# A change to a kernel

A Trainium2 kernel in Tile. Each change is traced through the code before it is run; then its result is given, and at the end why.

## The inputs

From the reference program:

~~~python
D_MODEL = 1024
BATCH = 1
SEQ = 1024
DEPTH = 1
PLE_DIM = 256
CONV_HEADS = 8
CONV_HEAD_DIM = 64
CONV_WIDTH = CONV_HEADS * CONV_HEAD_DIM
CONV_K = 3
MLA_HEADS = 8
Q_LORA = 256
KV_LORA = 128
QK_NOPE = 64
QK_ROPE = 32
V_HEAD = 64
MLA_WIDTH = MLA_HEADS * V_HEAD
D_MIX = CONV_WIDTH + MLA_WIDTH
D_IN = 3 * CONV_WIDTH + Q_LORA + KV_LORA + QK_ROPE
D_FF = 2816
FFN_CONV_K = 3
Q_BLOCK = 128
ROPE_THETA = 10000.0
EPS = 1e-6
kernel_name = "hybrid_shortconv_mla_convffn_ple"
_first_inputs = setup_inputs
_narrow_inputs = setup_inputs
~~~

The reference program's inputs, by name, type and shape:

~~~text
x: float32 [1, 1024, 1024]
p: float32 [1, 1, 1024, 256]
norm_mix_g: float32 [1, 1024]
w_in: float32 [1, 1024, 1952]
conv_w: float32 [1, 3, 512]
q_norm_g: float32 [1, 256]
w_uq: float32 [1, 256, 768]
kv_norm_g: float32 [1, 128]
w_ukv: float32 [1, 128, 1024]
w_o: float32 [1, 1024, 1024]
norm_ffn_g: float32 [1, 1024]
w_up: float32 [1, 1024, 5632]
ffn_conv_w: float32 [1, 3, 5632]
ffn_conv_b: float32 [1, 5632]
w_down: float32 [1, 2816, 1024]
ple_norm_g: float32 [1, 1024]
w_ple_gate: float32 [1, 1024, 1024]
w_ple_proj: float32 [1, 256, 1024]
final_norm_g: float32 [1024]
~~~

## The kernel

This version passes the check below.

~~~python
from contextlib import ExitStack
import concourse.bass as bass
import concourse.tile as tile
from concourse import mybir
from concourse._compat import with_exitstack
F32 = mybir.dt.float32
FR = mybir.dt.float32r
I32 = mybir.dt.int32
AF = mybir.ActivationFunctionType
ALU = mybir.AluOpType
AX = mybir.AxisListType
P = 128
S = 1024
D = 1024
H = 8
NC_ = D // P
NFF = 22
EPS = 1e-6
SCALE = 96.0 ** -0.5
GROUPS = [4, 4, 4, 4, 3, 3]
POOLW = 256
ACTN = (0, 3, 6)
V_MIX, V_FFN, V_PLE, V_FIN, V_Q, V_KV, V_CW, V_FW, V_FB = 0, 8, 16, 24, 32, 34, 35, 47, 179
NV = 223
U_CONV, U_OC, U_OM, U_UP, U_GATE, U_PROJ = 0, 12, 16, 20, 64, 72
@with_exitstack
def tile_block(ctx, tc, xT, pT, wlat, wun, wdn, wuq, wukv, vecs, cst, out):
    nc = tc.nc
    mm = nc.tensor.matmul
    act = nc.scalar.activation
    tt = nc.vector.tensor_tensor
    ptt = nc.gpsimd.tensor_tensor
    stt = nc.vector.scalar_tensor_tensor
    ctx.enter_context(tc.manual_schedule(engines={mybir.EngineType.PE}))
    def pool(name, side, bufs=1):
        st = ExitStack()
        p = st.enter_context(tc.tile_pool(name=name, bufs=bufs, side=side, reuse_waits="tile"))
        return p, st.close
    const, const_done = pool("const", "left")
    wp, wp_done = pool("wp", "left", 2)
    tmp, tmp_done = pool("tmp", "left", 4)
    ps = ctx.enter_context(tc.tile_pool(name="ps", bufs=2, space=bass.MemoryType.PSUM))
    dram = ctx.enter_context(tc.tile_pool(name="dram", bufs=1, space=bass.MemoryType.DRAM))
    f = lambda t: t.bitcast(F32)
    HALF = [slice(0, 512), slice(512, 1024)]
    tpool = [tmp]
    def ft(dt=F32, shape=None):
        return tpool[0].tile(shape or [P, S], dt, name="tmp")
    def big():
        return ps.tile([P, S], F32, name="big")
    def small():
        return ps.tile([P, 512], F32, name="small", bufs=4)
    def halves(p):
        return [p[:, s] for s in HALF]
    def pieces(acc):
        if isinstance(acc, list):
            return [(acc[i], HALF[i]) for i in range(2)]
        return [(acc, slice(0, S))]
    clock = [0.0]
    later = []
    def defer(us, fn):
        later.append((clock[0] + us, len(later), fn))
    def tick(us):
        clock[0] += us
        while True:
            due = [x for x in later if x[0] <= clock[0]]
            if not due:
                return
            x = min(due)
            later.remove(x)
            x[2]()
    def flush():
        while later:
            x = min(later)
            later.remove(x)
            x[2]()
    vec = const.tile([P, NV], F32, name="vec")
    nc.scalar.dma_start(out=vec, in_=vecs)
    ident = const.tile([P, P], F32, name="ident")
    ones = const.tile([P, 1], F32, name="ones")
    nc.vector.memset(ones, 1.0)
    eps = const.tile([P, 1], F32, name="eps")
    nc.vector.memset(eps, EPS)
    warm = const.tile([P, 1], F32, name="warm")
    act(out=warm, in_=eps, func=AF.Copy)
    onesr = const.tile([P, P], FR, name="onesr")
    nc.vector.memset(f(onesr), 1.0)
    def vc(i):
        return vec[:, i:i + 1]
    def load_raw(src, n=1024, eng=None):
        raw = wp.tile([P, n], F32, name="wraw", bufs=3)
        (eng or nc.sync).dma_start(out=raw, in_=src)
        return raw
    def load_unit(src, n=1024):
        raw = load_raw(src, n)
        wh = wp.tile([P, n], FR, name="whi")
        wl = wp.tile([P, n], FR, name="wlo")
        act(out=wh, in_=raw, func=AF.Copy)
        ptt(out=wl, in0=raw, in1=f(wh), op=ALU.subtract)
        return wh, wl
    def gemm(acc, wh, wl, xh, xl, first, last, sl=HALF):
        hv = acc if isinstance(acc, list) else halves(acc)
        for p, s in zip(hv, sl):
            mm(p, wh, xh[:, s], start=first, stop=False)
        for p, s in zip(hv, sl):
            mm(p, wh, xl[:, s], start=False, stop=False)
        for p, s in zip(hv, sl):
            mm(p, wl, xh[:, s], start=False, stop=last)
        tick(0.00127 * sum(x.stop - x.start for x in sl))
    def blocks(acc, w, base, xh, xl, ks, n):
        for k in ks:
            c = slice((base + k) * P, (base + k) * P + P)
            gemm(acc, w[0][:, c], w[1][:, c], xh[k], xl[k], k == 0, k == n - 1)
    def unit_gemm(u, xh, xl, acc=None):
        w = load_unit(wun[u])
        acc = acc or big()
        blocks(acc, w, 0, xh, xl, range(8), 8)
        return acc
    def rsqrt(y, v, t):
        ts = nc.vector.tensor_scalar
        yi = y.bitcast(I32)
        ts(out=yi, in0=v.bitcast(I32), scalar1=1, scalar2=None, op0=ALU.logical_shift_right)
        ts(out=yi, in0=yi, scalar1=-1.0, scalar2=float(0x5F3759DF), op0=ALU.mult, op1=ALU.add)
        for _ in range(3):
            act(out=t, in_=y, func=AF.Square)
            stt(out=t, in0=t, scalar=-0.5, in1=v, op0=ALU.mult, op1=ALU.mult)
            stt(out=y, in0=t, scalar=1.5, in1=y, op0=ALU.add, op1=ALU.mult)
    def rbc(ss, dim, r, wait, then, gap=0.5, sh=None, sl=None):
        n = ss.shape[1]
        sh = sh or ft(FR)[:, 0:n]
        sl = sl or ft(FR)[:, 0:n]
        nc.vector.tensor_copy(out=sh, in_=ss)
        tt(out=sl, in0=ss, in1=f(sh), op=ALU.subtract)
        q = ft()[:, 0:n]
        parts = [slice(c, min(c + 512, n)) for c in range(0, n, 512)]
        def part(i):
            s = parts[i]
            p = small()[:, 0:s.stop - s.start]
            mm(p, onesr, sh[:, s], start=True, stop=False)
            mm(p, onesr, sl[:, s], start=False, stop=True)
            act(out=ss[:, s], in_=p, func=AF.Identity, scale=1.0 / dim, bias=eps)
            rsqrt(r[:, s], ss[:, s], q[:, s])
            if i + 1 < len(parts):
                defer(gap, lambda: part(i + 1))
            else:
                then(r)
        defer(wait, lambda: part(0))
    def rbc_last(sums, dim, then):
        n = sums[0].shape[1] // P
        p8 = small()
        for t in range(n):
            for i, ss in enumerate(sums):
                mm(p8[:, t:t + 1], ss[:, t * P:t * P + P], ones, start=i == 0, stop=i == len(sums) - 1)
        v, y, t = [const.tile([P, n], F32, name=m) for m in ("rv", "ry", "rt")]
        nc.vector.tensor_scalar(out=v, in0=p8[:, 0:n], scalar1=1.0 / dim, scalar2=EPS, op0=ALU.mult, op1=ALU.add)
        act(out=t, in_=v, func=AF.Sqrt)
        nc.vector.reciprocal(out=y, in_=t)
        stt(out=t, in0=y, scalar=-0.5, in1=y, op0=ALU.mult, op1=ALU.mult)
        tt(out=t, in0=t, in1=v, op=ALU.mult)
        stt(out=y, in0=t, scalar=1.5, in1=y, op0=ALU.add, op1=ALU.mult)
        p = small()[:, 0:n * P]
        for t in range(n):
            mm(p[:, t * P:t * P + P], y[:, t:t + 1].to_broadcast([P, P]), ident, start=True, stop=True)
        then(p)
    def conv3(src, w, bias):
        t = ft()
        if bias is None:
            act(out=t, in_=src, func=AF.Copy, scale=vc(w + 1))
        else:
            act(out=t, in_=src, func=AF.Identity, scale=vc(w + 1), bias=vc(bias))
        stt(out=t[:, 1:S], in0=src[:, 0:S - 1], scalar=vc(w), in1=t[:, 1:S], op0=ALU.mult, op1=ALU.add)
        stt(out=t[:, 0:S - 1], in0=src[:, 1:S], scalar=vc(w + 2), in1=t[:, 0:S - 1], op0=ALU.mult, op1=ALU.add)
        return t
    def split(src, hi, lo, eng=None):
        nc.scalar.copy(out=hi, in_=src)
        (eng or nc.gpsimd).tensor_tensor(out=lo, in0=src, in1=f(hi), op=ALU.subtract)
    def split_gain(x, g, hi, lo):
        act(out=hi, in_=x, func=AF.Copy, scale=g)
        stt(out=lo, in0=x, scalar=g, in1=f(hi), op0=ALU.mult, op1=ALU.subtract)
    def square_acc(ss, x, first, eng=None):
        if first:
            act(out=ss, in_=x, func=AF.Square)
        else:
            q = ft()[:, 0:x.shape[1]]
            act(out=q, in_=x, func=AF.Square)
            (eng or nc.gpsimd).tensor_tensor(out=ss, in0=ss, in1=q, op=ALU.add)
    def times(out_, acc, b):
        for p, s in pieces(acc):
            tt(out=out_[:, s], in0=p, in1=b[:, s], op=ALU.mult)
    latp, lat_done = pool("latp", "left")
    hp, h_done = pool("hp", "right")
    rawp, raw_done = pool("rawp", "right")
    qh = [latp.tile([P, S], FR, name=f"qh{i}") for i in range(2)]
    ql = [latp.tile([P, S], FR, name=f"ql{i}") for i in range(2)]
    kvh = latp.tile([P, S], FR, name="kvh")
    kvl = latp.tile([P, S], FR, name="kvl")
    T = latp.tile([P, S], F32, name="ropet")
    kth = [latp.tile([P, S], FR, name=f"kth{i}") for i in range(3)]
    ktl = [latp.tile([P, S], FR, name=f"ktl{i}") for i in range(3)]
    hh = [hp.tile([P, S], FR, name=f"hh{c}") for c in range(NC_)]
    hl = [hp.tile([P, S], FR, name=f"hl{c}") for c in range(NC_)]
    ss = rawp.tile([P, S], F32, name="ss")
    pq = [big(), big()]
    pkv = [small(), small()]
    pkr = [small(), small()]
    for c in range(NC_):
        raw = load_raw(wlat[c], 448)
        x = ft()
        if c == 0:
            for s in HALF:
                nc.sync.dma_start(out=x[:, s], in_=xT[c][:, s])
        else:
            nc.sync.dma_start(out=x, in_=xT[c])
        if c == 1:
            nc.sync.dma_start(out=ident, in_=cst[:, S:S + P])
        wh = wp.tile([P, 512], FR, name="whi")
        wl = wp.tile([P, 384], FR, name="wlo")
        nc.vector.tensor_copy(out=wh[:, 0:384], in_=raw[:, 0:384])
        nc.vector.tensor_copy(out=wh[:, 448:512], in_=raw[:, 384:448])
        if c == 0:
            for s in HALF:
                nc.vector.tensor_scalar(out=hh[c][:, s], in0=x[:, s], scalar1=vc(V_MIX), scalar2=None, op0=ALU.mult)
            for s in HALF:
                stt(out=hl[c][:, s], in0=x[:, s], scalar=vc(V_MIX), in1=f(hh[c])[:, s], op0=ALU.mult, op1=ALU.subtract)
        else:
            split_gain(x, vc(V_MIX + c), hh[c], hl[c])
        tt(out=wl, in0=raw[:, 0:384], in1=f(wh)[:, 0:384], op=ALU.subtract)
        tt(out=wh[:, 384:448], in0=raw[:, 384:448], in1=f(wh)[:, 448:512], op=ALU.subtract)
        square_acc(ss, x, c == 0)
        a, z = c == 0, c == NC_ - 1
        gemm(pq[0], wh[:, 0:128], wl[:, 0:128], hh[c], hl[c], a, z)
        gemm(pq[1], wh[:, 128:256], wl[:, 128:256], hh[c], hl[c], a, z)
        gemm(pkv, wh[:, 256:384], wl[:, 256:384], hh[c], hl[c], a, z)
        for h in range(2):
            mm(pkr[h], wh[:, 384:512], hh[c][:, HALF[h]], start=a, stop=False)
        for h in range(2):
            mm(pkr[h], wh[:, 384:512], hl[c][:, HALF[h]], start=False, stop=z)
        tick(0.87)
    nc.sync.dma_start(out=T, in_=cst[:, 0:S])
    rawq = [rawp.tile([P, S], F32, name=f"rawq{i}") for i in range(2)]
    rawkv = rawp.tile([P, S], F32, name="rawkv")
    rawkr = rawp.tile([P, S], F32, name="rawkr")
    nc.vector.tensor_copy(out=rawq[0], in_=pq[0])
    nc.scalar.copy(out=rawq[1], in_=pq[1])
    krt = ft()
    for h in range(2):
        s = HALF[h]
        nc.scalar.copy(out=rawkv[:, s], in_=pkv[h])
        nc.scalar.copy(out=krt[64:128, s], in_=pkr[h][0:64])
        tt(out=rawkr[64:128, s], in0=pkr[h][64:128], in1=krt[64:128, s], op=ALU.add)
    def lat_norm(rows, dim, g, his, los):
        for i, t in enumerate(rows):
            square_acc(ss, t, i == 0)
        def then(r):
            for i, t in enumerate(rows):
                stt(out=t, in0=t, scalar=vc(g + i), in1=r, op0=ALU.mult, op1=ALU.mult)
                split(t, his[i], los[i])
        r = rawp.tile([P, S], F32, name="rbc")
        defer(14.0, lambda: rbc(ss, dim, r, 6.0, then, sh=kth[1], sl=kth[2]))
    r1 = [None]
    def lat_q():
        for t in rawq:
            ptt(out=t, in0=t, in1=r1[0], op=ALU.mult)
        lat_norm(rawq, 256, V_Q, qh, ql)
    def lat_kv():
        ptt(out=rawkv, in0=rawkv, in1=r1[0], op=ALU.mult)
        lat_norm([rawkv], 128, V_KV, [kvh], [kvl])
    def k_split(b, r, c, src):
        act(out=kth[b][r, c], in_=src, func=AF.Copy, scale=SCALE)
        stt(out=ktl[b][r, c], in0=src, scalar=SCALE, in1=f(kth[b])[r, c], op0=ALU.mult, op1=ALU.subtract)
    def lat_kr():
        tt(out=rawkr[64:128], in0=rawkr[64:128], in1=r1[0][64:128], op=ALU.mult)
        tt(out=rawkr[64:128], in0=rawkr[64:128], in1=T[64:128], op=ALU.mult)
        sw = ft()
        nc.scalar.copy(out=sw[64:96], in_=rawkr[96:128])
        nc.scalar.copy(out=sw[96:128], in_=rawkr[64:96])
        tt(out=sw[64:128], in0=sw[64:128], in1=rawkr[64:128], op=ALU.add)
        k_split(0, slice(64, 128), slice(0, S), sw[64:128])
        for i in range(1, 3):
            nc.vector.tensor_copy(out=kth[i][64:128], in_=f(kth[0])[64:128])
            nc.vector.tensor_copy(out=ktl[i][64:128], in_=f(ktl[0])[64:128])
    def set_r1(r):
        r1[0] = r
        defer(10, lat_q)
        defer(42, lat_kv)
        defer(80, lat_kr)
    rbc(ss, D, hp.tile([P, S], F32, name="rbc"), 6.0, set_r1)
    ycp, yc_done = pool("ycp", "left")
    yh, yl = [], []
    for b in range(4):
        pc = unit_gemm(U_CONV + 3 * b, hh, hl)
        t0 = ft()
        times(t0, pc, r1[0])
        pg = unit_gemm(U_CONV + 3 * b + 1, hh, hl)
        ptt(out=t0, in0=t0, in1=r1[0], op=ALU.mult)
        tt(out=t0, in0=pg, in1=t0, op=ALU.mult)
        t1 = conv3(t0, V_CW + 3 * b, None)
        ptt(out=t1, in0=t1, in1=r1[0], op=ALU.mult)
        pb = unit_gemm(U_CONV + 3 * b + 2, hh, hl)
        tt(out=t1, in0=pb, in1=t1, op=ALU.mult)
        a = ycp.tile([P, S], FR, name=f"ych{b}")
        z = ycp.tile([P, S], FR, name=f"ycl{b}")
        split(t1, a, z)
        yh.append(a)
        yl.append(z)
    flush()
    raw_done()
    h_done()
    yp, y_done = pool("yp", "right")
    atp, at_done = pool("atp", "right")
    YH = [yp.tile([P, S], FR, name=f"ymh{i}") for i in range(4)]
    YL = [yp.tile([P, S], FR, name=f"yml{i}") for i in range(4)]
    V = [atp.tile([P, H, P], FR, name=f"v{k}") for k in range(8)]
    kwh = atp.tile([P, 512], FR, name="kwh")
    kwl = atp.tile([P, 512], FR, name="kwl")
    raw = load_raw(wukv)
    vwh = atp.tile([P, 512], FR, name="vwh")
    vwl = atp.tile([P, 512], FR, name="vwl")
    nc.scalar.copy(out=vwh, in_=raw[:, 512:1024])
    ptt(out=vwl, in0=raw[:, 512:1024], in1=f(vwh), op=ALU.subtract)
    nc.scalar.copy(out=kwh, in_=raw[:, 0:512])
    ptt(out=kwl, in0=raw[:, 0:512], in1=f(kwh), op=ALU.subtract)
    def v_chunk(k):
        c = slice(k * P, k * P + P)
        p = small()
        mm(p, kvh[:, c], vwh, start=True, stop=False)
        mm(p, kvh[:, c], vwl, start=False, stop=False)
        mm(p, kvl[:, c], vwh, start=False, stop=True)
        p3 = p.rearrange("p (h v) -> p h v", v=64)
        nc.scalar.copy(out=V[k][:, :, 0:64], in_=p3)
        tt(out=V[k][:, :, 64:128], in0=p3, in1=f(V[k])[:, :, 0:64], op=ALU.subtract)
        tick(0.65)
    def k_pair(h, n):
        p = small()
        c = slice(h * 64, h * 64 + P)
        gemm([p], kwh[:, c], kwl[:, c], kvh, kvl, True, True, [HALF[n]])
        for i in range(2):
            k_split((h + i) % 3, slice(0, 64), HALF[n], p[i * 64:i * 64 + 64])
    uq = [None]
    def q_head(h, n):
        if h % 2 == 0 and n == 0:
            uq[0] = load_unit(wuq[h // 2], 512)
        if n == 0:
            qT[h] = [atp.tile([P, S], FR, name=m, bufs=2) for m in ("qth", "qtl")]
        p = small()
        s = HALF[n]
        wh, wl = uq[0]
        for k in range(2):
            c = slice(k * 256 + (h % 2) * P, k * 256 + (h % 2) * P + P)
            gemm([p], wh[:, c], wl[:, c], qh[k], ql[k], k == 0, k == 1, [s])
        q = ft()[:, 0:512]
        tt(out=q, in0=p, in1=T[:, s], op=ALU.mult)
        split(q, qT[h][0][:, s], qT[h][1][:, s])
    qT = {}
    x1d = dram.tile([NC_, P, S], F32, name="x1d")
    oc = {}
    ow = {}
    def out_conv(d, ks):
        if d % 2 == 0 and ks[0] == 0:
            ow[d // 2] = load_unit(wun[U_OC + d // 2])
        if d not in oc:
            oc[d] = [small(), small()] if d == 7 else big()
        blocks(oc[d], ow[d // 2], d % 2 * 4, yh, yl, ks, 4)
        if ks[-1] == 3:
            x = ft()
            nc.sync.dma_start(out=x, in_=xT[d])
            for p, s in pieces(oc[d]):
                tt(out=x[:, s], in0=p, in1=x[:, s], op=ALU.add)
            nc.sync.dma_start(out=x1d[d], in_=x)
    NT = 8 * H
    E_ = {}
    PT = {}
    def scores(i):
        h = i // 8
        c = slice(i % 8 * P, i % 8 * P + P)
        qa, qz = qT[h]
        ka, kz = kth[h % 3], ktl[h % 3]
        p = big()
        for s in HALF:
            mm(p[:, s], qa[:, c], ka[:, s], start=True, stop=False)
        for s in HALF:
            mm(p[:, s], qa[:, c], kz[:, s], start=False, stop=False)
        for s in HALF:
            mm(p[:, s], qz[:, c], ka[:, s], start=False, stop=True)
        m = const.tile([P, 1], F32, name="mx", bufs=4)
        su = const.tile([P, 1], F32, name="sm", bufs=4)
        nc.vector.tensor_reduce(m, p, AX.X, ALU.max, negate=True)
        e = ft()
        act(out=e, in_=p, func=AF.Exp, bias=m, accum_out=su)
        nc.vector.reciprocal(out=su, in_=su)
        w = S - POOLW
        if i % 8 in ACTN:
            act(out=e[:, 0:w], in_=e[:, 0:w], func=AF.Copy, scale=su)
        else:
            nc.vector.tensor_scalar(out=e[:, 0:w], in0=e[:, 0:w], scalar1=su, scalar2=None, op0=ALU.mult)
        if POOLW:
            nc.gpsimd.tensor_scalar(out=e[:, w:S], in0=e[:, w:S], scalar1=su, scalar2=None, op0=ALU.mult)
        E_[i] = e
        tick(1.3)
    def transposes(i):
        if i % 2 == 0:
            PT[i // 2] = (ptp.tile([P, 8, 256], FR, name="pth"), ptp.tile([P, 8, 256], FR, name="ptl"))
        pth, ptl = PT[i // 2]
        e = E_.pop(i)
        qs = slice(i % 2 * P, i % 2 * P + P)
        for g in range(2):
            t = small().rearrange("p (k q) -> p k q", q=P)
            for k in range(4):
                nc.tensor.transpose(t[:, k, :], e[:, (g * 4 + k) * P:(g * 4 + k) * P + P], ident)
            ks = slice(g * 4, g * 4 + 4)
            nc.scalar.copy(out=pth[:, ks, qs], in_=t)
            tt(out=ptl[:, ks, qs], in0=t, in1=f(pth)[:, ks, qs], op=ALU.subtract)
        tick(0.87)
    def values(j):
        h = j // 4
        pth, ptl = PT.pop(j)
        o = small()[:, 0:256]
        for k in range(8):
            if k < 7:
                mm(o, V[k][:, h, :], pth[:, k, :], start=k == 0, stop=False)
            mm(o[0:64], V[k][:, h, 0:64], ptl[:, k, :], start=False, stop=False)
        mm(o, V[7][:, h, :], pth[:, 7, :], start=False, stop=True)
        b = slice(h % 2 * 64, h % 2 * 64 + 64)
        c = slice(j % 4 * 256, j % 4 * 256 + 256)
        y = yp.tile([P, 256], F32, name="yt", bufs=3)
        nc.scalar.copy(out=y[b], in_=o[64:128])
        tt(out=y[b], in0=o[0:64], in1=y[b], op=ALU.add)
        nc.gpsimd.tensor_copy(out=YH[h // 2][b, c], in_=y[b])
        ptt(out=YL[h // 2][b, c], in0=y[b], in1=f(YH[h // 2])[b, c], op=ALU.subtract)
        tick(1.75)
    out_conv(0, [0, 1, 2])
    out_conv(1, [0, 1, 2])
    for k in range(2):
        v_chunk(k)
        out_conv(k, [3])
    for d in range(2, NC_):
        if d == 7:
            scores(0)
        out_conv(d, [0, 1, 2, 3])
        if d == 7:
            scores(1)
        v_chunk(d)
        if d in (3, 4):
            k_pair(0, d - 3)
        if d in (4, 5):
            q_head(0, d - 4)
    yc_done()
    ptp, pt_done = pool("ptp", "left", 2)
    for i in range(NT):
        h = i // 8
        if i + 2 < NT:
            scores(i + 2)
        transposes(i)
        if i % 2 == 0 and i >= 2:
            values(i // 2 - 1)
        if i % 8 in (0, 1) and h % 2 == 1 and h < H - 1:
            k_pair(h + 1, i % 8)
        if i % 8 in (2, 4) and h < H - 1:
            q_head(h + 1, i % 8 // 2 - 1)
    at_done()
    pt_done()
    lat_done()
    xp, x_done = pool("xp", "left")
    x1 = [xp.tile([P, S], F32, name=f"x{c}") for c in range(NC_)]
    for d in range(NC_):
        nc.sync.dma_start(out=x1[d], in_=x1d[d])
    accs = {}
    ws = {}
    def out_mla(d, ks):
        if d % 2 == 0 and ks[0] == 0:
            ws[d // 2] = load_unit(wun[U_OM + d // 2])
        if d not in accs:
            accs[d] = [small(), small()] if d == 2 else big()
        blocks(accs[d], ws[d // 2], d % 2 * 4, YH, YL, ks, 4)
    out_mla(0, [0, 1, 2])
    out_mla(1, [0, 1, 2])
    values(NT // 2 - 1)
    out_mla(2, [0, 1, 2])
    ss = xp.tile([P, S], F32, name="ss")
    hh = [xp.tile([P, S], FR, name=f"hh{c}") for c in range(NC_)]
    hl = [xp.tile([P, S], FR, name=f"hl{c}") for c in range(NC_)]
    for d in range(NC_):
        out_mla(d, [3] if d < 3 else [0, 1, 2, 3])
        for p, s in pieces(accs[d]):
            tt(out=x1[d][:, s], in0=p, in1=x1[d][:, s], op=ALU.add)
        split_gain(x1[d], vc(V_FFN + d), hh[d], hl[d])
        square_acc(ss, x1[d], d == 0)
    y_done()
    gp, g_done = pool("gp", "right", 6)
    tmpb, tmpb_done = pool("tmpb", "right", 4)
    tpools = [tmp, tmpb]
    cnt = [0]
    r2 = [None]
    pend = []
    def ff_evac(c, j, acc, ab):
        a = ft()
        times(a, acc, r2[0])
        ab.append(conv3(a, V_FW + 3 * (2 * c + j), V_FB + 2 * c + j))
        if j == 0:
            act(out=ab[0], in_=ab[0], func=AF.Silu)
        else:
            g, u = ab
            tt(out=g, in0=g, in1=u, op=ALU.mult)
            a = gp.tile([P, S], FR, name="guh")
            z = gp.tile([P, S], FR, name="gul")
            split(g, a, z)
            done[c] = (a, z)
    def ff_chunk(c):
        ab = []
        tpool[0] = tmpb if c % 2 else tmp
        for j in range(2):
            acc = unit_gemm(U_UP + 2 * c + j, hh, hl, [small(), small()] if c == 1 and j == 0 else None)
            if r2[0] is None:
                pend.append((c, j, acc, ab))
            else:
                ff_evac(c, j, acc, ab)
    def set_r2(r):
        r2[0] = r
        while pend:
            ff_evac(*pend.pop(0))
    ph, wj = [], []
    def prep(src, lst):
        raw = load_raw(src)
        pair = (gp.tile([P, S], FR, name="guh"), gp.tile([P, S], FR, name="gul"))
        split(raw, *pair, nc.vector)
        lst.append(pair)
    done = {}
    rbc(ss, D, xp.tile([P, S], F32, name="rbc"), 9.0, set_r2)
    nxt = 0
    col = 0
    c0 = 0
    for g, n in enumerate(GROUPS):
        last = g == len(GROUPS) - 1
        ahead = c0 + n + 1 if g < len(GROUPS) - 2 else NFF
        while nxt < ahead:
            ff_chunk(nxt)
            nxt += 1
        for d in range(NC_):
            if last and d in (0, 1, 3):
                prep(*[(pT[0], ph), (pT[1], ph), None, (wun[U_PROJ], wj)][d])
            if d % 2 == 0:
                w = load_unit(wdn[:, col:col + 2 * n * P], 2 * n * P)
                col += 2 * n * P
            p = big()
            blocks(p, w, d % 2 * n, [done[c0 + k][0] for k in range(n)], [done[c0 + k][1] for k in range(n)], range(n), n)
            tt(out=x1[d], in0=p, in1=x1[d], op=ALU.add)
            if last:
                if d == 0:
                    ss = xp.tile([P, S], F32, name="ss")
                    hh, hl = [], []
                hh.append(xp.tile([P, S], FR, name=f"hh{d}"))
                hl.append(xp.tile([P, S], FR, name=f"hl{d}"))
                split_gain(x1[d], vc(V_PLE + d), hh[d], hl[d])
                square_acc(ss, x1[d], d == 0)
        c0 += n
    prep(wun[U_PROJ + 1], wj)
    r3 = [None]
    gate_pend = []
    last_sq = []
    PARTS = [(0, 512), (512, 768), (768, 1024)]
    sf = [xp.tile([P, b - a], F32, name=f"sf{i}") for i, (a, b) in enumerate(PARTS)]
    def gate_evac(i, d, pg, pj):
        a, b = PARTS[i]
        s = slice(a, b)
        g = ft()[:, 0:b - a]
        tt(out=g, in0=pg, in1=r3[0][:, s], op=ALU.mult)
        act(out=g, in_=g, func=AF.Sigmoid)
        if b == S and d == NC_ - 1:
            act(out=warm, in_=g[:, 0:1], func=AF.Sqrt)
        z = ft()[:, 0:b - a]
        tt(out=z, in0=pj, in1=g, op=ALU.mult)
        tt(out=x1[d][:, s], in0=x1[d][:, s], in1=z, op=ALU.add)
        if b == S and d == NC_ - 1:
            tt(out=z, in0=x1[d][:, s], in1=x1[d][:, s], op=ALU.mult)
            last_sq.append(z)
        else:
            square_acc(sf[i], x1[d][:, s], d == 0, nc.vector)
        if b == S and d in (0, 1, 4):
            act(out=x1[d][:, s], in_=x1[d][:, s], func=AF.Copy, scale=vc(V_FIN + d))
    def set_r3(r):
        r3[0] = r
        while gate_pend:
            gate_evac(*gate_pend.pop(0))
    def final(i):
        a, b = PARTS[i]
        def put(d, o, r):
            stt(out=o, in0=x1[d][:, a:b], scalar=vc(V_FIN + d), in1=r, op0=ALU.mult, op1=ALU.mult)
        def put_late(d, r):
            o = x1[d][:, a:b]
            put(d, o, r)
            nc.sync.dma_start(out=out[d][:, a:b], in_=o)
        def run(r):
            if b < S:
                for d in range(NC_):
                    defer(9.0 + 2.0 * d, lambda d=d: put_late(d, r))
                return
            tpool[0] = tmpb
            rs = ft()[:, 0:b - a]
            nc.scalar.copy(out=rs, in_=r)
            for i, (d0, d1) in enumerate(((2, 3), (0, 5), (1, 6), (4, 7))):
                tpool[0] = tmp if i < 3 else tmpb
                o = ft(F32, [P, 2, b - a])
                for j, d in enumerate((d0, d1)):
                    if d in (0, 1, 4):
                        ptt(out=o[:, j], in0=x1[d][:, a:b], in1=rs, op=ALU.mult)
                    else:
                        put(d, o[:, j], r)
                eng = nc.scalar if i % 2 else nc.sync
                eng.dma_start(out=out[d0:d1 + 1:d1 - d0, :, a:b].rearrange("d p t -> p d t"), in_=o)
        return run
    rbc(ss, D, xp.tile([P, S], F32, name="rbc"), 8.0, set_r3)
    for i, (a, b) in enumerate(PARTS):
        s = slice(a, b)
        for d in range(NC_):
            w = load_unit(wun[U_GATE + d])
            if i == 0 and d in (2, 3):
                pg, pj = small(), small()
            elif i == 0:
                p = big()
                pg, pj = p[:, 0:512], p[:, 512:1024]
            else:
                p = small()
                pg, pj = p[:, 0:256], p[:, 256:512]
            for k in range(2):
                c = slice((d % 4 * 2 + k) * P, (d % 4 * 2 + k) * P + P)
                gemm([pj], wj[d // 4][0][:, c], wj[d // 4][1][:, c], ph[k][0], ph[k][1], k == 0, k == 1, [s])
            for k in range(NC_):
                c = slice(k * P, k * P + P)
                gemm([pg], w[0][:, c], w[1][:, c], hh[k], hl[k], k == 0, k == NC_ - 1, [s])
            if r3[0] is None:
                gate_pend.append((i, d, pg, pj))
            else:
                gate_evac(i, d, pg, pj)
        if b < S:
            rbc(sf[i], D, xp.tile([P, b - a], F32, name="rf"), 5.0, final(i))
        else:
            rbc_last([sf[i]] + last_sq, D, final(i))
    flush()
    tmpb_done()
    g_done()
    x_done()
    tmp_done()
    wp_done()
    const_done()
def _constants():
    import numpy as np
    dim = 32
    pos = np.arange(S, dtype=np.float32)
    inv = (np.float32(10000.0) ** (-np.arange(0, dim, 2, dtype=np.float32) / np.float32(dim))).astype(np.float32)
    ang = pos[None, :] * inv[:, None]
    cos, sin = np.cos(ang), np.sin(ang)
    c = np.zeros((P, S + P), np.float32)
    c[0:64, 0:S] = 1.0
    c[64:80, 0:S] = cos
    c[80:96, 0:S] = cos
    c[96:112, 0:S] = -sin
    c[112:128, 0:S] = sin
    c[:, S:] = np.eye(P, dtype=np.float32)
    return c
def kernel(**inputs):
    import numpy as np
    import concourse.bacc as bacc
    from concourse.bass_utils import run_bass_kernel_spmd
    a = {k: np.asarray(v) for k, v in inputs.items()}
    cat = np.concatenate
    def chunks(w):
        return w.reshape(-1, P, w.shape[1])
    def unit(w):
        return np.ascontiguousarray(chunks(w).transpose(1, 0, 2)).reshape(P, -1)
    def units_dk(w, per):
        k, n = w.shape[0] // P, w.shape[1] // P
        t = w.reshape(k, P, n // per, per, P).transpose(2, 1, 3, 0, 4)
        return [t[i].reshape(P, -1) for i in range(n // per)]
    w_in, w_o, w_up, w_dn = a["w_in"][0], a["w_o"][0], a["w_up"][0], a["w_down"][0]
    us = []
    for b in range(4):
        for o in (0, 1024, 512):
            us.append(unit(w_in[:, o + b * P:o + b * P + P]))
    us += units_dk(w_o[0:512], 2)
    us += units_dk(w_o[512:1024], 2)
    for c in range(NFF):
        for o in (0, NFF * P):
            us.append(unit(w_up[:, o + c * P:o + c * P + P]))
    dn = []
    c0 = 0
    for n in GROUPS:
        dn += units_dk(w_dn[c0 * P:(c0 + n) * P], 2)
        c0 += n
    for d in range(NC_):
        us.append(unit(a["w_ple_gate"][0][:, d * P:d * P + P]))
    us += units_dk(a["w_ple_proj"][0], 4)
    def swap(w):
        return cat([w[..., 16:32], w[..., 0:16]], -1)
    kr = w_in[:, 1920:1952]
    wlat = cat([w_in[:, 1536:1952], swap(kr)], 1).reshape(NC_, P, 448)
    uq = a["w_uq"][0].reshape(2, P, H, 96)
    uq = cat([uq, swap(uq[..., 64:96])], -1)
    uq = uq.reshape(2, P, 4, 256).transpose(2, 1, 0, 3).reshape(4, P, 512)
    ukv = a["w_ukv"][0].reshape(P, H, 2, 64).transpose(0, 2, 1, 3).reshape(P, 1024)
    def col(v):
        return v.reshape(-1, P).T
    def convw(w):
        n = w.shape[1] // P
        return w.reshape(3, n, P).transpose(2, 1, 0)
    fw = convw(a["ffn_conv_w"][0]).reshape(P, 2, NFF, 3).transpose(0, 2, 1, 3).reshape(P, -1)
    fb = col(a["ffn_conv_b"][0]).reshape(P, 2, NFF).transpose(0, 2, 1).reshape(P, -1)
    vecs = cat([col(a["norm_mix_g"][0]), col(a["norm_ffn_g"][0]), col(a["ple_norm_g"][0]),
                col(a["final_norm_g"]), col(a["q_norm_g"][0]), col(a["kv_norm_g"][0]),
                convw(a["conv_w"][0]).reshape(P, -1), fw, fb], 1)
    arrs = {
        "xT": a["x"][0].T.reshape(NC_, P, S),
        "pT": a["p"][0, 0].T.reshape(2, P, S),
        "wlat": wlat,
        "wun": np.stack(us),
        "wdn": cat(dn, 1),
        "wuq": uq,
        "wukv": ukv,
        "vecs": vecs,
        "cst": _constants(),
    }
    nc = bacc.Bacc("TRN2", target_bir_lowering=False, num_devices=1, dynamic_dma_scratch_size=1024)
    arrays, args = {}, []
    for k, v in arrs.items():
        v = np.ascontiguousarray(v)
        assert v.dtype == np.float32
        arrays[f"in_{k}_dram"] = v
        args.append(nc.dram_tensor(f"in_{k}_dram", v.shape, F32, kind="ExternalInput").ap())
    args.append(nc.dram_tensor("out_0_dram", (NC_, P, S), F32, kind="ExternalOutput").ap())
    with tile.TileContext(nc, schedule_with_timeline_sim=True) as tc:
        tile_block(tc, *args)
    r = run_bass_kernel_spmd(nc, [arrays], core_ids=[0])
    o = r.results[0]["out_0_dram"]
    return np.ascontiguousarray(o.reshape(D, S).T).reshape(1, S, D)
~~~

## The check

Each version is built for the chip and then run in the instruction-level simulator with its race detector on. The run must end, and the outputs must be finite and agree with the reference within bounds. A version can fail by a data race, a semaphore race, a deadlock, NaN or inf, wrong values, a read of memory that it has not written, or a refusal by the build. The simulator fills memory that was never written with NaN and refuses most reads of bytes that still belong to an earlier tile. Tile gives a tile its slot at its first write; tiles of one tag take their slots in the order in which the code first writes them, while other ready work may be reordered; a deadlock over slots is found when the kernel is built.

## Change 1, to the kernel above

~~~diff
--- before.py
+++ after.py
@@ -17,7 +17,7 @@
 NFF = 22
 EPS = 1e-6
 SCALE = 96.0 ** -0.5
-GROUPS = [4, 4, 4, 4, 3, 3]
+DGROUPS = [3, 3, 3, 2]
 POOLW = 256
 ACTN = (0, 3, 6)
 V_MIX, V_FFN, V_PLE, V_FIN, V_Q, V_KV, V_CW, V_FW, V_FB = 0, 8, 16, 24, 32, 34, 35, 47, 179
@@ -39,7 +39,9 @@
     const, const_done = pool("const", "left")
     wp, wp_done = pool("wp", "left", 2)
     tmp, tmp_done = pool("tmp", "left", 4)
-    ps = ctx.enter_context(tc.tile_pool(name="ps", bufs=2, space=bass.MemoryType.PSUM))
+    pst = ExitStack()
+    ps = pst.enter_context(tc.tile_pool(name="ps", bufs=2, space=bass.MemoryType.PSUM, reuse_waits="tile"))
+    ps_done = pst.close
     dram = ctx.enter_context(tc.tile_pool(name="dram", bufs=1, space=bass.MemoryType.DRAM))
     f = lambda t: t.bitcast(F32)
     HALF = [slice(0, 512), slice(512, 1024)]
@@ -48,8 +50,9 @@
         return tpool[0].tile(shape or [P, S], dt, name="tmp")
     def big():
         return ps.tile([P, S], F32, name="big")
+    smallf = [lambda: ps.tile([P, 512], F32, name="small", bufs=4)]
     def small():
-        return ps.tile([P, 512], F32, name="small", bufs=4)
+        return smallf[0]()
     def halves(p):
         return [p[:, s] for s in HALF]
     def pieces(acc):
@@ -98,14 +101,14 @@
         act(out=wh, in_=raw, func=AF.Copy)
         ptt(out=wl, in0=raw, in1=f(wh), op=ALU.subtract)
         return wh, wl
-    def gemm(acc, wh, wl, xh, xl, first, last, sl=HALF):
+    def gemm(acc, wh, wl, xh, xl, first, last, sl=HALF, more=False):
         hv = acc if isinstance(acc, list) else halves(acc)
         for p, s in zip(hv, sl):
-            mm(p, wh, xh[:, s], start=first, stop=False)
+            mm(p, wh, xh[:, s], start=first, stop=False, skip_group_check=more)
         for p, s in zip(hv, sl):
-            mm(p, wh, xl[:, s], start=False, stop=False)
+            mm(p, wh, xl[:, s], start=False, stop=False, skip_group_check=more)
         for p, s in zip(hv, sl):
-            mm(p, wl, xh[:, s], start=False, stop=last)
+            mm(p, wl, xh[:, s], start=False, stop=last, skip_group_check=more)
         tick(0.00127 * sum(x.stop - x.start for x in sl))
     def blocks(acc, w, base, xh, xl, ks, n):
         for k in ks:
@@ -460,10 +463,13 @@
     at_done()
     pt_done()
     lat_done()
-    xp, x_done = pool("xp", "left")
-    x1 = [xp.tile([P, S], F32, name=f"x{c}") for c in range(NC_)]
+    xt, xt_done = pool("xt", "left", 9)
+    sp, s_done = pool("sp", "left")
+    plp, pl_done = pool("plp", "left")
+    x1 = [xt.tile([P, S], F32, name="xt") for c in range(NC_)]
     for d in range(NC_):
         nc.sync.dma_start(out=x1[d], in_=x1d[d])
+    x2d = dram.tile([NC_, P, S], F32, name="x2d")
     accs = {}
     ws = {}
     def out_mla(d, ks):
@@ -476,89 +482,259 @@
     out_mla(1, [0, 1, 2])
     values(NT // 2 - 1)
     out_mla(2, [0, 1, 2])
-    ss = xp.tile([P, S], F32, name="ss")
-    hh = [xp.tile([P, S], FR, name=f"hh{c}") for c in range(NC_)]
-    hl = [xp.tile([P, S], FR, name=f"hl{c}") for c in range(NC_)]
+    ss = ft()
+    ph = []
     for d in range(NC_):
         out_mla(d, [3] if d < 3 else [0, 1, 2, 3])
         for p, s in pieces(accs[d]):
             tt(out=x1[d][:, s], in0=p, in1=x1[d][:, s], op=ALU.add)
-        split_gain(x1[d], vc(V_FFN + d), hh[d], hl[d])
         square_acc(ss, x1[d], d == 0)
+        nc.sync.dma_start(out=x2d[d], in_=x1[d])
+        if d in (3, 4):
+            raw = load_raw(pT[d - 3])
+            ph.append((plp.tile([P, S], FR, name=f"pth{d}"), plp.tile([P, S], FR, name=f"ptl{d}")))
+            split(raw, *ph[-1])
     y_done()
-    gp, g_done = pool("gp", "right", 6)
-    tmpb, tmpb_done = pool("tmpb", "right", 4)
-    tpools = [tmp, tmpb]
-    cnt = [0]
-    r2 = [None]
-    pend = []
-    def ff_evac(c, j, acc, ab):
-        a = ft()
-        times(a, acc, r2[0])
-        ab.append(conv3(a, V_FW + 3 * (2 * c + j), V_FB + 2 * c + j))
-        if j == 0:
-            act(out=ab[0], in_=ab[0], func=AF.Silu)
-        else:
-            g, u = ab
-            tt(out=g, in0=g, in1=u, op=ALU.mult)
-            a = gp.tile([P, S], FR, name="guh")
-            z = gp.tile([P, S], FR, name="gul")
-            split(g, a, z)
-            done[c] = (a, z)
-    def ff_chunk(c):
-        ab = []
-        tpool[0] = tmpb if c % 2 else tmp
-        for j in range(2):
-            acc = unit_gemm(U_UP + 2 * c + j, hh, hl, [small(), small()] if c == 1 and j == 0 else None)
-            if r2[0] is None:
-                pend.append((c, j, acc, ab))
+    ps_done()
+    pb = ctx.enter_context(tc.tile_pool(name="pb", bufs=8, space=bass.MemoryType.PSUM, reuse_waits="tile"))
+    def bank():
+        return pb.tile([P, 512], F32, name="bk")
+    smallf[0] = bank
+    T1S, T2S = HALF
+    def moving(y1, y2, one, two):
+        b = {}
+        def put(name, src, mk, n):
+            h, z = mk(), mk()
+            nc.scalar.copy(out=h, in_=src)
+            tt(out=z, in0=src, in1=f(h), op=ALU.subtract)
+            if n == 1:
+                b[name[0]] = (h, z)
             else:
-                ff_evac(c, j, acc, ab)
-    def set_r2(r):
-        r2[0] = r
-        while pend:
-            ff_evac(*pend.pop(0))
-    ph, wj = [], []
-    def prep(src, lst):
-        raw = load_raw(src)
-        pair = (gp.tile([P, S], FR, name="guh"), gp.tile([P, S], FR, name="gul"))
-        split(raw, *pair, nc.vector)
-        lst.append(pair)
-    done = {}
-    rbc(ss, D, xp.tile([P, S], F32, name="rbc"), 9.0, set_r2)
-    nxt = 0
+                for m, s in zip(name, HALF):
+                    b[m] = (h[:, s], z[:, s])
+        put(["b11"], y1[:, T1S], one, 1)
+        put(["b21", "b22"], y2, two, 2)
+        sub = ALU.subtract
+        tt(out=y1[:, T1S], in0=y1[:, T2S], in1=y1[:, T1S], op=sub)
+        tt(out=y1[:, T2S], in0=y2[:, T2S], in1=y1[:, T2S], op=sub)
+        put(["t1", "t3"], y1, two, 2)
+        tt(out=y2[:, T2S], in0=y2[:, T2S], in1=y1[:, T1S], op=sub)
+        tt(out=y2[:, T1S], in0=y2[:, T1S], in1=y2[:, T2S], op=sub)
+        put(["t4", "t2"], y2, two, 2)
+        return b
+    def stationary(g, u, n, mid, mk):
+        lo, hi = slice(0, n), slice(n, 2 * n)
+        a = {}
+        def put(names, src, h, z, eng):
+            nc.scalar.copy(out=h, in_=src)
+            eng.tensor_tensor(out=z, in0=src, in1=f(h), op=ALU.subtract)
+            for i, m in enumerate(names):
+                c = slice(i * n, i * n + n)
+                a[m] = (h[:, c], z[:, c])
+        w2 = lambda m: wp.tile([P, 2 * n], FR, name=m)
+        put(["a11", "a12"], g, w2("whi"), w2("wlo"), nc.vector)
+        s14, s23 = mk("s14"), mk("s23")
+        tt(out=s14[:, lo], in0=u[:, lo], in1=u[:, hi], op=ALU.add)
+        tt(out=s23[:, lo], in0=s14[:, lo], in1=g[:, lo], op=ALU.subtract)
+        tt(out=s14[:, hi], in0=g[:, hi], in1=s23[:, lo], op=ALU.subtract)
+        put(["s1", "s4"], s14, mid(2), mid(2), nc.vector)
+        tt(out=s23[:, hi], in0=g[:, lo], in1=u[:, lo], op=ALU.subtract)
+        put(["s2", "s3"], s23, mid(2), mid(2), nc.vector)
+        put(["a22"], u[:, hi], mid(1), mid(1), nc.gpsimd)
+        return a
+    FULL = [slice(0, 512)]
+    TERMS = {1: ("a11", "b11"), 2: ("a12", "b21"), 3: ("s4", "b22"), 4: ("a22", "t4"),
+             5: ("s1", "t1"), 6: ("s2", "t2"), 7: ("s3", "t3")}
+    BANK = {1: 0, 2: 0, 6: 1, 7: 1, 4: 1, 5: 2, 3: 2}
+    FIRST = (1, 6, 5)
+    class Unit:
+        def __init__(self, a, bs, read):
+            self.a, self.bs, self.read, self.banks = a, bs, read, {}
+        def step(self, i):
+            m = BANK[i]
+            if i in FIRST:
+                self.banks[m] = bank()
+            p = self.banks[m]
+            wh, wl = self.a[TERMS[i][0]]
+            n = len(self.bs)
+            for k, b in enumerate(self.bs):
+                c = slice(k * P, k * P + P)
+                xh, xl = b[TERMS[i][1]]
+                gemm([p], wh[:, c], wl[:, c], xh, xl, i in FIRST and k == 0, k == n - 1, FULL, i not in FIRST)
+            self.read(i, p)
+    held = [None]
+    def run(unit):
+        for i in (1, 6, 5, 2, 7, 3):
+            unit.step(i)
+            if i == 1 and held[0]:
+                held[0].step(4)
+        held[0] = unit
+    def run_last():
+        held[0].step(4)
+        held[0] = None
+    bxp, bx_done = pool("bx", "right")
+    pjd = dram.tile([NC_, P, S], F32, name="pjd")
+    gud = dram.tile([NFF, P, S], F32, name="gud")
+    hf = []
+    b1 = lambda: bxp.tile([P, 512], FR, name="b1", bufs=24)
+    b2 = lambda: bxp.tile([P, S], FR, name="b2", bufs=8)
+    bt = lambda: xt.tile([P, S], FR, name="xt")
+    def up_moving(r):
+        sub = ALU.subtract
+        bs = [{} for _ in range(4)]
+        def put(src, h, z):
+            nc.scalar.copy(out=h, in_=src)
+            tt(out=z, in0=src, in1=f(h), op=sub)
+            return h, z
+        def norm(c):
+            stt(out=x1[c], in0=x1[c], scalar=vc(V_FFN + c), in1=r, op0=ALU.mult, op1=ALU.mult)
+        for k in range(4):
+            norm(k)
+            bs[k]["b11"] = put(x1[k][:, T1S], b1(), b1())
+        for k in range(4):
+            tt(out=x1[k][:, T1S], in0=x1[k][:, T2S], in1=x1[k][:, T1S], op=sub)
+            bs[k]["t1"] = put(x1[k][:, T1S], b1(), b1())
+        for k in range(4):
+            norm(k + 4)
+            h, z = put(x1[k + 4], b2(), b2())
+            for m, s in zip(("b21", "b22"), HALF):
+                bs[k][m] = (h[:, s], z[:, s])
+        for k in range(4):
+            tt(out=x1[k][:, T2S], in0=x1[k + 4][:, T2S], in1=x1[k][:, T2S], op=sub)
+            bs[k]["t3"] = put(x1[k][:, T2S], b1(), b1())
+        for k in range(4):
+            y1, y2 = x1[k], x1[k + 4]
+            tt(out=y2[:, T2S], in0=y2[:, T2S], in1=y1[:, T1S], op=sub)
+            tt(out=y2[:, T1S], in0=y2[:, T1S], in1=y2[:, T2S], op=sub)
+        for k in range(4):
+            h, z = put(x1[k + 4], bt(), bt())
+            for m, s in zip(("t4", "t2"), HALF):
+                bs[k][m] = (h[:, s], z[:, s])
+        hf.extend(bs)
+    rbc(ss, D, plp.tile([P, S], F32, name="rbc"), 9.0, up_moving)
+    for d in range(NC_):
+        if d % 4 == 0:
+            wj = load_unit(wun[U_PROJ + d // 4])
+        acc = [bank(), bank()]
+        for k in range(2):
+            c = slice((d % 4 * 2 + k) * P, (d % 4 * 2 + k) * P + P)
+            gemm(acc, wj[0][:, c], wj[1][:, c], ph[k][0], ph[k][1], k == 0, k == 1)
+        t = ft()
+        for p, s in pieces(acc):
+            nc.scalar.copy(out=t[:, s], in_=p)
+        nc.sync.dma_start(out=pjd[d], in_=t)
+    pl_done()
+    tmpb, tmpb_done = pool("tmpb", "left", 4)
+    def up_unit(c):
+        raws = [load_raw(wun[U_UP + 2 * c + j]) for j in range(2)]
+        mid = lambda n: sp.tile([P, n * 512], FR, name=f"wm{n}", bufs=6 if n == 2 else 4)
+        a = stationary(raws[0], raws[1], 512, mid, lambda m: sp.tile([P, S], F32, name=m))
+        ag, au = tmp.tile([P, S], F32, name="tmp"), tmp.tile([P, S], F32, name="tmp")
+        add = lambda o, p, q: tt(out=o, in0=p, in1=q, op=ALU.add)
+        out_ = []
+        def read(i, p):
+            g1, g2, u1, u2 = ag[:, T1S], ag[:, T2S], au[:, T1S], au[:, T2S]
+            if i == 1:
+                nc.scalar.copy(out=u1, in_=p)
+            elif i == 6:
+                add(g2, p, u1)
+            elif i == 5:
+                add(u2, p, u1)
+            elif i == 2:
+                nc.scalar.copy(out=g1, in_=p)
+            elif i == 7:
+                add(u2, p, u2)
+            elif i == 3:
+                add(g2, p, g2)
+                tpool[0] = tmpb
+                t = conv3(ag, V_FW + 6 * c, V_FB + 2 * c)
+                act(out=t, in_=t, func=AF.Silu)
+                out_.append(t)
+            else:
+                add(u1, p, u1)
+                tpool[0] = tmpb
+                t = conv3(au, V_FW + 6 * c + 3, V_FB + 2 * c + 1)
+                tt(out=t, in0=out_[0], in1=t, op=ALU.mult)
+                nc.sync.dma_start(out=gud[c], in_=t)
+        return Unit(a, hf, read)
+    pair = [up_unit(0), up_unit(1)]
+    for i in (1, 5, 2, 3, 6, 7, 4):
+        for unit in pair:
+            unit.step(i)
+    for c in range(2, NFF):
+        run(up_unit(c))
+    run_last()
+    tmpb_done()
+    s_done()
+    xt_done()
+    bx_done()
+    tpool[0] = tmp
+    xp, x_done = pool("xp", "left")
+    x1 = [xp.tile([P, S], F32, name=f"x{c}") for c in range(NC_)]
+    for d in range(NC_):
+        nc.sync.dma_start(out=x1[d], in_=x2d[d])
+    g1s = [xp.tile([P, 512], F32, name=f"g{j}") for j in range(4)]
+    sp, s_done = pool("sq", "left")
+    bxp, bx_done = pool("by", "right")
+    e1 = lambda: bxp.tile([P, 512], FR, name="e1", bufs=8)
+    e2 = lambda: bxp.tile([P, S], FR, name="e2", bufs=21)
+    def group_moving(pairs):
+        bs = []
+        for q in pairs:
+            y = [tmp.tile([P, S], F32, name="tmp") for _ in range(2)]
+            for j in range(2):
+                nc.sync.dma_start(out=y[j], in_=gud[2 * q + j])
+            bs.append(moving(y[0], y[1], e1, e2))
+        return bs
+    def down_unit(col, pairs, bs, j, gi):
+        n = len(pairs) * P
+        raws = []
+        for i in range(2):
+            raws.append(load_raw(wdn[:, col + 2 * n * i:col + 2 * n * i + 2 * n], 2 * n))
+        mid = lambda m: sp.tile([P, m * n], FR, name=f"wm{m}", bufs=6 if m == 2 else 4)
+        a = stationary(raws[0], raws[1], n, mid, lambda m: sp.tile([P, 2 * n], F32, name=m))
+        xa, xb = x1[2 * j], x1[2 * j + 1]
+        def add(o, p):
+            tt(out=o, in0=p, in1=o, op=ALU.add)
+        def read(i, p):
+            if i == 1:
+                if gi == 0:
+                    nc.scalar.copy(out=g1s[j], in_=p)
+                else:
+                    add(g1s[j], p)
+            else:
+                add({2: xa[:, T1S], 6: xa[:, T2S], 5: xb[:, T2S], 7: xb[:, T2S], 3: xa[:, T2S], 4: xb[:, T1S]}[i], p)
+            if gi == len(DGROUPS) - 1:
+                if i == 1:
+                    for o in (xa[:, T2S], xb[:, T1S], xb[:, T2S]):
+                        tt(out=o, in0=o, in1=g1s[j], op=ALU.add)
+                if i == 4:
+                    for d in (2 * j, 2 * j + 1):
+                        hh.append(e2())
+                        hl.append(e2())
+                        split_gain(x1[d], vc(V_PLE + d), hh[d], hl[d])
+                        square_acc(ss, x1[d], d == 0)
+        return Unit(a, bs, read)
+    hh, hl = [], []
+    ss = xp.tile([P, S], F32, name="ss")
     col = 0
-    c0 = 0
-    for g, n in enumerate(GROUPS):
-        last = g == len(GROUPS) - 1
-        ahead = c0 + n + 1 if g < len(GROUPS) - 2 else NFF
-        while nxt < ahead:
-            ff_chunk(nxt)
-            nxt += 1
-        for d in range(NC_):
-            if last and d in (0, 1, 3):
-                prep(*[(pT[0], ph), (pT[1], ph), None, (wun[U_PROJ], wj)][d])
-            if d % 2 == 0:
-                w = load_unit(wdn[:, col:col + 2 * n * P], 2 * n * P)
-                col += 2 * n * P
-            p = big()
-            blocks(p, w, d % 2 * n, [done[c0 + k][0] for k in range(n)], [done[c0 + k][1] for k in range(n)], range(n), n)
-            tt(out=x1[d], in0=p, in1=x1[d], op=ALU.add)
-            if last:
-                if d == 0:
-                    ss = xp.tile([P, S], F32, name="ss")
-                    hh, hl = [], []
-                hh.append(xp.tile([P, S], FR, name=f"hh{d}"))
-                hl.append(xp.tile([P, S], FR, name=f"hl{d}"))
-                split_gain(x1[d], vc(V_PLE + d), hh[d], hl[d])
-                square_acc(ss, x1[d], d == 0)
-        c0 += n
-    prep(wun[U_PROJ + 1], wj)
+    q0 = 0
+    for gi, n in enumerate(DGROUPS):
+        bs = group_moving(range(q0, q0 + n))
+        for j in range(4):
+            run(down_unit(col, range(q0, q0 + n), bs, j, gi))
+            col += 4 * n * P
+        q0 += n
+    run_last()
+    s_done()
+    tl, tl_done = pool("tl", "left")
+    tmpb, tmpb_done = pool("tmpb", "left", 3)
     r3 = [None]
     gate_pend = []
     last_sq = []
     PARTS = [(0, 512), (512, 768), (768, 1024)]
-    sf = [xp.tile([P, b - a], F32, name=f"sf{i}") for i, (a, b) in enumerate(PARTS)]
+    sf = [tl.tile([P, b - a], F32, name=f"sf{i}") for i, (a, b) in enumerate(PARTS)]
+    pjs = {}
     def gate_evac(i, d, pg, pj):
         a, b = PARTS[i]
         s = slice(a, b)
@@ -608,22 +784,14 @@
                 eng = nc.scalar if i % 2 else nc.sync
                 eng.dma_start(out=out[d0:d1 + 1:d1 - d0, :, a:b].rearrange("d p t -> p d t"), in_=o)
         return run
-    rbc(ss, D, xp.tile([P, S], F32, name="rbc"), 8.0, set_r3)
+    rbc(ss, D, tl.tile([P, S], F32, name="rbc"), 8.0, set_r3)
     for i, (a, b) in enumerate(PARTS):
         s = slice(a, b)
         for d in range(NC_):
             w = load_unit(wun[U_GATE + d])
-            if i == 0 and d in (2, 3):
-                pg, pj = small(), small()
-            elif i == 0:
-                p = big()
-                pg, pj = p[:, 0:512], p[:, 512:1024]
-            else:
-                p = small()
-                pg, pj = p[:, 0:256], p[:, 256:512]
-            for k in range(2):
-                c = slice((d % 4 * 2 + k) * P, (d % 4 * 2 + k) * P + P)
-                gemm([pj], wj[d // 4][0][:, c], wj[d // 4][1][:, c], ph[k][0], ph[k][1], k == 0, k == 1, [s])
+            pj = tl.tile([P, 512], F32, name="pj", bufs=4)[:, 0:b - a]
+            nc.sync.dma_start(out=pj, in_=pjd[d][:, s])
+            pg = bank()[:, 0:b - a]
             for k in range(NC_):
                 c = slice(k * P, k * P + P)
                 gemm([pg], w[0][:, c], w[1][:, c], hh[k], hl[k], k == 0, k == NC_ - 1, [s])
@@ -632,12 +800,13 @@
             else:
                 gate_evac(i, d, pg, pj)
         if b < S:
-            rbc(sf[i], D, xp.tile([P, b - a], F32, name="rf"), 5.0, final(i))
+            rbc(sf[i], D, tl.tile([P, b - a], F32, name="rf"), 5.0, final(i))
         else:
             rbc_last([sf[i]] + last_sq, D, final(i))
     flush()
     tmpb_done()
-    g_done()
+    tl_done()
+    bx_done()
     x_done()
     tmp_done()
     wp_done()
@@ -682,10 +851,12 @@
         for o in (0, NFF * P):
             us.append(unit(w_up[:, o + c * P:o + c * P + P]))
     dn = []
-    c0 = 0
-    for n in GROUPS:
-        dn += units_dk(w_dn[c0 * P:(c0 + n) * P], 2)
-        c0 += n
+    q0 = 0
+    for n in DGROUPS:
+        w = w_dn[2 * q0 * P:2 * (q0 + n) * P].reshape(n, 2, P, 4, 2, P)
+        for j in range(4):
+            dn.append(np.ascontiguousarray(w[:, :, :, j].transpose(2, 3, 1, 0, 4)).reshape(P, -1))
+        q0 += n
     for d in range(NC_):
         us.append(unit(a["w_ple_gate"][0][:, d * P:d * P + P]))
     us += units_dk(a["w_ple_proj"][0], 4)
~~~

### Trace

1. The hunks, in order.
 - `GROUPS` becomes `DGROUPS = [3, 3, 3, 2]`, counting chunk pairs.
 - PSUM pool `ps` gets its own stack and `ps_done`. `small()` goes through `smallf`.
 - `gemm` takes `more`, passed as `skip_group_check`.
 - `xp` gives way to `xt` (9 slots), `sp` and `plp`. There are new DRAM tiles `x2d`, `pjd` and `gud`.
 - The MLA output loop stores `x1` to `x2d` and prepares `ph`.
 - PSUM pool `pb` has eight one-bank slots. New helpers are `moving`, `stationary`, `Unit`, `run` and `up_moving`.
 - The PLE projection moves ahead of the FFN. The up phase has `up_unit`, a special `pair`, then `run` for c = 2..21.
 - The down phase has `group_moving` and `down_unit`, and the tail reads `pj` from `pjd`.
 - The host packs `dn` by pairs.

2. Host packing. `sum(DGROUPS)` = 11 pairs = 22 chunks = NFF. The reshape `(n, 2, P, 4, 2, P)` and transpose `(2, 3, 1, 0, 4)` give per partition [output half, k half, pair, column]: 4·n·128 columns. `down_unit` loads two pieces of 2·n·128 and `col += 4 * n * P` with n = pairs. The counts agree.

3. PSUM. `ps` holds 2·4 KiB + 4·2 KiB = 16 KiB, and closes before `pb` takes 8·2 KiB = 16 KiB. `reuse_waits="tile"` is set on both. Later users call `bank()` or `small()`, which now means `bank`, and no `big()` remains after it. Closed.

4. SBUF peak, at the projection. The constants come to 896 + 512 + 512 + 3·32 + 8·32 + 3·32 = 2368 bytes. In KiB: `wp` 12+8+8 = 28, `tmp` 16, `xt` 36, `sp` 24 (`wm2`·6) + 8 (`wm1`·4) + 8 (`s14`, `s23`) = 40, `plp` 16+4 = 20, `bx` 24·2 + 8·4 = 80. That is 220 KiB = 225280, total 227648 bytes. 224 KiB less the 1024 bytes of DMA scratch is 228352. It fits by at most 704 bytes. The attention peak of the passing code is 226624 by the same count. The down phase has `xp` 44, `sq` 30, `by` 16+84 = 100, with `wp` and `tmp` 44: 218 KiB, smaller. The tail swaps 30 KiB of `sq` for `tl` 18 + `tmpb` 12. Fits.

5. Does `up_moving` run before `hf` is read? `rbc` defers 9.0, and each full `gemm` ticks 1.30. The seventh (d = 3, k = 0) reaches 9.10 and fires part 0; the eighth fires part 1 and `then`. Tmp slots at that point are `ss`, `sh`, `sl`, `q` = 4, with no projection `t` written between parts 0 and 1. `hf` is full before `pair` is built. Closed.

6. Slots in `up_moving`. `b1()` is called 8 + 8 + 8 = 24 times for 24 slots, `b2()` 8 for 8. `bt()` is called 8 times in `xt`: one spare slot plus four freed by x1[0..3], whose last reads are in the preceding loop, serves h and z for k = 0, 1 and h for k = 2. z for k = 2 takes x1[4]'s slot, and k = 3 takes those of x1[5] and x1[6], each already released by its own put. No cycle.

7. Algebra of the products. The code leaves y1 = (t1, t3) = (B12−B11, B22−B12), and y2[T2S] = t2 = B22−t1. Then `y2[:, T1S] = y2[:, T1S] - y2[:, T2S]` is B21−t2, so `t4` has its sign turned and is added. `s1 = A21+A22`, `s2 = s1−A11`, `s3 = A11−A21`, `s4 = A12−s2`. The banks sum P1+P2, P6+P7+P4 and P5+P3. The PSUM page of the Trainium skill says a matmul without `first_mm` adds where the bit is set. Each unit owns whole banks, so a later `start` in another bank clears nothing here.

8. `read` in the order of `run`: (1, 6, 5, 2, 7, 3), then 4.
 - i=1: u1 = P1.
 - i=6: `add(g2, p, u1)`: g2 = P6+P1.
 - i=5: u2 = P5+P1.
 - i=2: g1 = P1+P2.
 - i=7: u2 = P6+P7+P5+P1.
 - i=3: `add(g2, p, g2)`: g2 = P5+P3+P6+P1, then `conv3(ag, ...)`.
 - i=4: u1 = P6+P7+P4+P1.
 All four quadrants are right, for c = 2..21.

9. The first two units do not use `run`. The loop is `for i in (1, 5, 2, 3, 6, 7, 4): for unit in pair: unit.step(i)`. Slots first: two units ask for 8 `wm2` tiles against 6. Unit 1's `s2`/`s3` pair waits for unit 0's `s1`/`s4`, last used in step 3, and is needed only at step 6. No deadlock. Banks: 3 per unit, 6 of 8. Is the bank order kept? 5 opens bank 2 before 3 uses it, and 6 opens bank 1 before 7 and 4. Yes.

10. Does `read` tolerate that order? For unit 0:
 - i=1 writes u1, half of `au`.
 - i=5 writes u2, the other half of `au`.
 - i=2 writes g1 = `ag[:, T1S]`, the first write of the tile `ag`.
 - i=3 executes `add(g2, p, g2)`, that is `tt(out=ag[:, T2S], in0=p, in1=ag[:, T2S])`. The only initial write of g2 is in the branch `elif i == 6: add(g2, p, u1)`, which is issued two places later.
 So in1 is 512 columns of `ag` that nothing has written under this tile. `ag` is a fresh `tmp` tile from `tmp.tile([P, S], F32, name="tmp")`, and no memset or DMA fills it. Its slot was used earlier by `ss`, `sh`, `sl`, `q` or a projection `t`, so the bytes still belong to an earlier tile. Reordering cannot help: the i=6 write follows the i=3 read and write of the same bytes, so tracked dependences keep it behind.

11. What follows in the same unit. `conv3(ag, ...)` reads all of `ag` with that half unset, and i=6 then overwrites g2 after the gate has been taken. Even with finite leftovers, gate chunks 0 and 1 would be wrong in columns 512..1023. That is a second consequence of the same order, met later.

12. Down phase slots. Old and new groups of three pairs want 18 + 18 `e2` tiles with 21 slots. Before the held step 4 only the six t4/t2 tiles stay, so 15 are free. The new step 1 needs just the three `b11` pairs in `e1`, and pair 2's `b11` comes after 12 `e2` tiles. The held step 4 can then issue. In the last group, 12 + 8 are live when j=2 asks for 4 more. Its second `e2` tile waits for matmuls of unit 3 that do not depend on it. No cycle.

13. Down `read` accumulates into `x1` loaded from `x2d`, and `g1s[j]` is written by a copy at gi=0, i=1, before any `add`. It only uses `run`, so its order is whole. `pjd` is written in the projection before the tail reads it, and `hh`/`hl` are appended for d = 0..7 before the gate units.

14. Weighing. Space, banks and slots close, with space tight at 704 bytes at most. The fault in step 10 is certain on every schedule and is the first met in execution: the first up pair reads `ag[:, T2S]` before any write of it. The wrong values of step 11 come behind it. The forecast is a refused read of another tile's leftover bytes.

Verdict before the run: it reads memory that it has not written, or goes out of bounds (chance of passing: 3 in 100).

### Result

The version read memory that it had not written, or went out of bounds.

~~~text
RuntimeError: Attempt to read data for sbuf tensor tmp_5182 (id: 625) accessed memory that's potentially conflicting with
  - tmp_5130 (line 50, id: 611)
~~~

## Trying a fix

Step 10 found this fault. tmp_5182 (id 625) is likely unit 0's `ag`; tmp_5130 (id 611), made at line 50 in `ft()`, is the slot's earlier tile. `read` must accept 3 before 6, because moving 6 forward can starve unit 1 of `wm2` slots.

~~~diff
--- before.py
+++ after.py
@@ -633,10 +633,17 @@
         add = lambda o, p, q: tt(out=o, in0=p, in1=q, op=ALU.add)
         out_ = []
+        seen = []
         def read(i, p):
             g1, g2, u1, u2 = ag[:, T1S], ag[:, T2S], au[:, T1S], au[:, T2S]
             if i == 1:
                 nc.scalar.copy(out=u1, in_=p)
-            elif i == 6:
-                add(g2, p, u1)
+            elif i in (3, 6):
+                add(g2, p, g2 if seen else u1)
+                seen.append(i)
+                if len(seen) == 2:
+                    tpool[0] = tmpb
+                    t = conv3(ag, V_FW + 6 * c, V_FB + 2 * c)
+                    act(out=t, in_=t, func=AF.Silu)
+                    out_.append(t)
             elif i == 5:
                 add(u2, p, u1)
@@ -645,10 +652,4 @@
             elif i == 7:
                 add(u2, p, u2)
-            elif i == 3:
-                add(g2, p, g2)
-                tpool[0] = tmpb
-                t = conv3(ag, V_FW + 6 * c, V_FB + 2 * c)
-                act(out=t, in_=t, func=AF.Silu)
-                out_.append(t)
             else:
                 add(u1, p, u1)
~~~

Whichever of products 3 and 6 comes first writes g2 from `u1`; the second adds to it and only then takes the gate, after g1 from product 2. Both orders give P1+P3+P5+P6, which also mends step 11. The TensorE order and the `wm2` and bank slots stay as traced. No tile is added. The remaining risk is a fault later in the up, down or tail phases, which the refused read would have hidden. Chance of passing: 79 in 100.

The patched version passed the check.

The pass confirms the repair as a whole. The patch cures the fault: the first of products 3 and 6 initialises g2, and the gate waits for both. It adds no order between TensorE steps and gives up no planned overlap or other part of the change. Running 6, 3, 7, 4 unit by unit after the shared steps 1, 5 and 2 is another possible mend, unrun: unit 0's step 3 would still come before unit 1's step 6 and free its `wm2` slots. So the words "`read` must accept 3 before 6" are too strong; they hold only while each step is issued for both units before the next. The patched version was not run on a chip.

## Why change 1 failed

The deciding rule comes from the setup: the simulator refuses most reads of bytes that still belong to an earlier tile. The later units were safe, because `run` puts 6 before 3. Before the change, `ff_evac` filled all of `a` with `times` from a finished accumulator before `conv3` read it. A chip would be harmed too: by the code, it would add stale bytes and then gate on an incomplete sum (not run).

The trace in hindsight. The forecast was right, and by the real cause. Step 10 decided it.

Step 11 is false in its range, "wrong in columns 512..1023". `conv3` adds `src[:, 1:S]` into `t[:, 0:S - 1]`, so column 511 takes source column 512 and the range is 511..1023. That second fault, the gate taken before P6 arrives, is absent from the patched version, because `conv3` now waits for both products.

The space total of 227648 bytes, at most 704 below the limit, and the slot counts of steps 6, 9 and 12 recount correctly. The failed run does not test what lies behind the fault; the pass of the patched version settles space, slots and algebra for the check.

To carry over. When partial products are accumulated by a callback keyed on step number, replay it for every step order the code uses, including a special order for the first units, and check that each accumulator half is initialised before its first in-place add and complete before its consumer runs.
